# A change to a kernel

A Trainium2 kernel in raw Bass. Each change is traced through the code before it is run; then its result is given, and at the end why.

## The inputs

From the reference program:

~~~python
D_MODEL = 1024
BATCH = 1
SEQ = 512
DEPTH = 2
DEC_BATCH = 1
DEC_SEQ = 32
PAST_LEN = 1024
CHUNK = 64
HEAD_DIM = 64
A_HEADS = D_MODEL // 256
A_V_DIM = 2 * HEAD_DIM
A_WIDTH = A_HEADS * A_V_DIM
R_HEADS = D_MODEL // 256
R_KEY_DIM = HEAD_DIM
R_V_DIM = HEAD_DIM
R_WIDTH = R_HEADS * R_V_DIM
C_WIDTH = D_MODEL // 4
CONV_WIDTH = 31
MIX_WIDTH = A_WIDTH + R_WIDTH + C_WIDTH
_IN_COLS = [A_HEADS * 2 * HEAD_DIM, A_HEADS * 2 * HEAD_DIM, A_WIDTH,
            R_HEADS * R_KEY_DIM, R_HEADS * R_KEY_DIM, R_WIDTH, R_WIDTH, 2 * C_WIDTH]
IN_WIDTH = sum(_IN_COLS)
IN_SPLITS = [sum(_IN_COLS[:i + 1]) for i in range(len(_IN_COLS) - 1)]
N_BUCKETS = 32
MAX_DISTANCE = 128
Q_BLOCK = 128
ROPE_BASE = 10000.0
N_EXPERTS = 16
N_GROUPS = 4
EXPERTS_PER_GROUP = N_EXPERTS // N_GROUPS
TOP_K = 2
D_EXPERT = 512
PLE_DIM = 256
ALPHA = (2 * DEPTH) ** 0.25
BETA = (8 * DEPTH) ** -0.25
LN_EPS = 1e-5
NEG_INF = -1e30
kernel_name = "hybrid_streaming_encoder_step"
~~~

The reference program's inputs, by name, type and shape:

~~~text
x_prompt: float32 [1, 512, 1024]
x_sample: float32 [1, 32, 1024]
p_prompt: float32 [2, 1, 512, 256]
p_sample: float32 [2, 1, 32, 256]
cache_k: float32 [2, 1, 1024, 4, 128]
cache_v: float32 [2, 1, 1024, 4, 128]
state_ret: float32 [2, 1, 4, 64, 64]
state_conv: float32 [2, 1, 30, 256]
ln_emb_g: float32 [1024]
ln_emb_b: float32 [1024]
rel_bias: float32 [32, 4]
w_router: float32 [1024, 16]
b_router: float32 [16]
w_in: float32 [2, 1024, 3072]
lam_q1: float32 [2, 64]
lam_k1: float32 [2, 64]
lam_q2: float32 [2, 64]
lam_k2: float32 [2, 64]
subln_g: float32 [2, 128]
dw_w: float32 [2, 31, 256]
dw_b: float32 [2, 256]
conv_ln_g: float32 [2, 256]
conv_ln_b: float32 [2, 256]
w_out: float32 [2, 1024, 1024]
ln1_g: float32 [2, 1024]
ln1_b: float32 [2, 1024]
w_exp_gate: float32 [2, 16, 1024, 512]
w_exp_up: float32 [2, 16, 1024, 512]
w_exp_down: float32 [2, 16, 512, 1024]
ln2_g: float32 [2, 1024]
ln2_b: float32 [2, 1024]
w_ple_gate: float32 [2, 1024, 1024]
b_ple_gate: float32 [2, 1024]
w_ple_proj: float32 [2, 256, 1024]
~~~

## The kernel

This version passes the check below. Parts that the changes do not touch are left out, as marked.

~~~python
from contextlib import ExitStack
import numpy as np
import concourse.bass as bass
from concourse import mybir
F32 = mybir.dt.float32
I32 = mybir.dt.int32
BF16 = mybir.dt.bfloat16
ALU = mybir.AluOpType
ACT = mybir.ActivationFunctionType
X = mybir.AxisListType.X
P = 128
D = 1024
DEPTH = 2
SEQ, DEC = 512, 32
TOK = SEQ + DEC
TILES = 5
# ... lines 17 to 23 left out
NE = 16
FF = 512
PLE = 256
KC = D // P
# ... lines 28 to 33 left out
MAXROUND = -(-MAXTILE // 2)
# ... lines 35 to 46 left out
def pieces(u):
    return PIECES[u:] if u == ATT_STEPS - 1 else PIECES[u:u + 1]
ROWS = [P] * 4 + [DEC]
def span(t):
# ... lines 51 to 57 stand in the diff
    for t in range(TILES):
        keys += [("in", 2, t)] + [("x0", t + 1, a) for a in range(2) if t + 1 < TILES]
    keys += [("hw",)]
    for g in (5, 0, 1):
        keys += [("in", g, b, half) for b in FEATURE_BLOCKS[g] for half in range(2)]
    keys += [("ktok", t) for t in range(TILES)]
    keys += [("convT", t) for t in range(TILES)] + [("tail",)]
    keys += [("rqkT", t) for t in range(TILES)]
    keys += [("kv", 0), ("kv", 1)]
    for t in range(TILES):
# ... lines 68 to 94 stand in the diff
UNITS += [("ck", 0), ("ck", 1), ("cv", 0), ("cv", 1)]
UNITS += [("wo", n, k) for n in range(2) for k in range(2)]
BEFORE_BLOCKS = len(UNITS)
UNITS += [("pg", n, k) for n in range(2) for k in range(2)]
UNIT_AT = {u: (n % SLOTS, n // SLOTS) for n, u in enumerate(UNITS)}
SLOT_USES = len(UNITS) // SLOTS
assert len(UNITS) % SLOTS == 0
BLOCK_UNITS = [("gate", 0), ("gate", 1), ("up", 0), ("up", 1), ("down", 0), ("down", 1)]
# ... lines 103 to 109 stand in the diff
def constants():
    c = {}
    c["ident"] = np.eye(P, dtype=np.float32)
    c["before"] = np.triu(np.ones((P, P)), 1).astype(np.float32)
# ... lines 114 to 117 left out
    bucket = np.where(rel > 0, 16, 0) + np.where(n < 8, n, np.minimum(large, 15))
# ... lines 119 to 149 left out
def encoder_step(nc, a, o, c):
    ctx = ExitStack()
    with ctx:
# ... lines 153 to 160 left out
        xT = sb("xT", [P, KC, TOK])
        bias_p = sb("bias_p", [P, H, 512])
        bias_s = sb("bias_s", [P, NKEY])
        region = sb("region", [P, 23552])
# ... lines 165 to 172 left out
        at = 0
        qT, at = part(at, H, TOK)
        mixT = [qT[:, kc, :] for kc in range(4)] + [xT[:, kc, :] for kc in range(4, KC)]
        kT, at = part(at, H, TOK)
        v_tok, at = part(at, TILES, 512)
        samp0 = at
        rqk, at = part(at, TILES, 512)
        rvg, at = part(at, TILES, 512)
        rqkT, at = part(at, 4, TOK)
        samp1 = at
        conv_at = at
        uT, at = part(at, 2, UPAD)
        cT, at = part(at, 2, UOUT)
        zero_at = at
        pbuf, at = part(at, 3, 2, 512)
        inner = region[:, at - 3072:at - 3072 + 2560].rearrange("p (t h i) -> p t h i", t=TILES, h=4)
        soft0 = at
        pT, at = part(at, 2, 512)
        o_tok, at = part(at, 2, 512)
# ... lines 192 to 194 left out
        c_tok, at = part(at, TILES, CH)
        assert at <= 23552, at
        at = samp0 + TILES * 512
        sp, at = part(at, 2, NKEY)
        spT, at = part(at, 9, P)
        so, at = part(at, 2, P)
        assert at <= samp1
        emb_lnp, _ = part(0, 2, D)
        sg, at = part(0, 512)
        hb, at = part(at, 512)
        hT, at = part(at, 4, P)
        gt, _ = part(0, D)
        assert at <= H * TOK
        back, after_back = part(H * TOK, SLOTS, 4 * 512)
        back = back.rearrange("p s (c n) -> p s c n", c=4)
        lnp, at = part(H * TOK, 2, D)
        bple, at = part(at, D)
        assert at <= H * TOK + 4096
        yg, at = part(H * TOK + 4096, 4, 2 * D)
        yg = yg.rearrange("p b (n d) -> p b n d", n=2)
        assert at == after_back
        wp, at = part(H * TOK + 8192, 2, D)
        prow, at = part(at, TILES, PLE)
        assert at <= after_back
        plp, at = part(after_back, TILES, D)
        lnp1, _ = part(after_back, 2, D)
        ye_at = at
# ... lines 222 to 228 stand in the diff
        flat = xT[:].rearrange("p c t -> p (c t)")
        xe = flat[:, 0:D]
        xeT = flat[:, D:2 * D].rearrange("p (c r) -> p c r", c=KC)
        hits, _ = part(512, 2 * TILES, MAXROUND)
        marks = region[:, 672:832].bitcast(BF16).rearrange("p (i n) -> p i n", i=2 * TILES)
        hot = region[:, 1536:2176].bitcast(BF16).rearrange("p (i n) -> p i n", i=2 * TILES)
        at = 2 * D
        b_rows, at = part(at, 3, 512)
        boh, at = part(at, NREL)
        relb, at = part(at, H)
        assert at <= zero_at
        zero, _ = part(zero_at, D)
        ident = sb("ident", [P, P])
# ... lines 242 to 244 left out
        before = sb("before", [P, P])
# ... lines 246 to 251 left out
        w_rt = sb("w_rt", [P, KC, NE])
# ... lines 253 to 278 left out
        slots = sb("slots", [P, MAXROUND], I32)
        seat = sb("seat", [P, 1], I32)
# ... lines 281 to 288 left out
        full = [sem(f"bank_full{i}") for i in range(8)]
# ... lines 290 to 306 left out
        ple_in = sem("ple_in")
# ... lines 308 to 319 left out
        x1_ready = sem("x1_ready")
        x2_ready = sem("x2_ready")
        root_ask = sem("root_ask")
        root_got = sem("root_got")
# ... lines 324 to 369 left out
        rt_exp = sem("router_exp")
        rt_max = sem("router_max")
# ... lines 372 to 375 left out
        xe_full = sem("xe_full")
# ... lines 377 to 396 left out
        pe_pass = sem("pe_pass")
        ve_pass = sem("ve_pass")
        sc_pass = sem("sc_pass")
        def use(key):
            return WHERE[key][0]
        def B(key):
            return bank[WHERE[key][0]]
        def taken(l, key):
            b, n = WHERE[key]
            return l * BANK_USES[b] + n
# ... lines 407 to 415 left out
        def _(sp_):
            e = sp_
            def hold(signal, count):
                e.wait_ge(signal, count)
                e.sem_inc(sp_pass, 1)
# ... lines 421 to 436 left out
            def released(l, u):
                if u[0] == "ck":
                    return ck_full[1], H * (l + 1)
                if u[0] == "cv":
                    return so_full, l + 1
# ... lines 442 to 448 stand in the diff
                    key = ("in", u[1], 4)
                return full[use(key)], taken(l, key) + 1
            for l in range(DEPTH):
                L = bass.ds(l, 1)
                def unit(u):
# ... lines 454 to 456 left out
                    elif n < SLOTS:
                        hold(ring_free, l + 1)
                    elif n < BEFORE_BLOCKS:
                        hold(*released(l, UNITS[n - SLOTS]))
                    if u[0] == "in":
                        src = one(w_in[:, L, u[2], :, u[1], :])
                    elif u[0] == "wo":
# ... lines 464 to 529 left out
                def early(name, n, lane):
                    s = BLOCK_SLOT[(name, n)]
                    if lane == 0:
                        e.dma_start(ring[:, s, :, :], weights(name, n, bass.ds(l * NE, 1))).then_inc(b_full[s], 16)
                    else:
                        e.dma_start(back[:, UNIT_ROOM[(name, n)], :, :], weights(name, n, bass.ds(l * NE + NE - 1, 1))).then_inc(z_full[s], 16)
                hold(out_v, 16 * TILES * (l + 1))
                hold(out_k, 16 * TILES * (l + 1) + 1)
                hold(ss_full, H * (l + 1))
                e.dma_start(lnp1[:, 0, :], a["ln1_g"][L].to_broadcast([P, D])).then_inc(ln1p_in, 16)
                e.dma_start(lnp1[:, 1, :], a["ln1_b"][L].to_broadcast([P, D])).then_inc(ln1p_in, 16)
                for n in range(2):
                    early("gate", n, 1)
                hold(soT_done, l + 1)
                e.dma_start(wp, a["w_ple_proj"].rearrange("l (c p) n -> p l c n", p=P)[:, L].rearrange("p l c n -> p (l c) n")).then_inc(ple_in, 16)
                e.dma_start(prow[:, 0:4, :], a["p_prompt"].rearrange("l b (t p) c -> p (l b) t c", p=P)[:, L].rearrange("p l t c -> p (l t) c")).then_inc(ple_in, 16)
                e.dma_start(prow[0:DEC, 4, :], a["p_sample"][L, 0].rearrange("l t c -> (l t) c")).then_inc(ple_in, 16)
                for n in range(2):
# ... lines 548 to 568 stand in the diff
                    front = bass.ds(l * NE + entry(0, k, 0, NE - 1), 1)
                    last = bass.ds(l * NE + entry(1, k, 0, NE - 1), 1)
                    new_front = entry(2, k, 0, 1)
                    new_last = entry(3, k, 0, 1)
                    for n in range(2):
                        s = BLOCK_SLOT[(name, n)]
                        read = {"gate": (gate_read, gate_full), "up": (up_read, up_full), "down": dn_full}[name][n]
                        hold(read, base + k + 1)
                        e.dma_start(ring[:, s, :, :], weights(name, n, front), cond=new_front).then_inc(b_full[s], 16)
                        e.dma_start(back[:, UNIT_ROOM[(name, n)], :, :], weights(name, n, last), cond=new_last).then_inc(z_full[s], 16)
                for name in ("gate", "up", "down"):
                    for n in range(2):
                        hold(b_full[BLOCK_SLOT[(name, n)]], 16 * (base + l + 1))
                        hold(z_full[BLOCK_SLOT[(name, n)]], 16 * (base + l + 1))
                    if name != "down":
# ... lines 584 to 611 left out
        def _(pl):
# ... lines 613 to 620 left out
            pl.iota(iota[:], [[1, P]], base=0, channel_multiplier=0, allow_small_or_imprecise_dtypes=True)
            pl.iota(token[:, 0, :].rearrange("p (n t) -> p n t", n=2), [[0, 2], [1, TILES]], base=0, channel_multiplier=0, allow_small_or_imprecise_dtypes=True)
            pl.iota(token[:, 1, :], [[0, 2 * TILES]], base=0, channel_multiplier=1, allow_small_or_imprecise_dtypes=True).then_inc(token_ready, 1)
# ... lines 624 to 626 left out
            pl.dma_start(BP.ap(), bass.AP(BS, REL0 - (SEQ - 1), [[NREL, H], [0, P], [1, PWIDE]])).then_inc(bias_spread, 16)
            pl.dma_start(BD.ap(), bass.AP(BS, 0, [[NREL, H], [0, DEC], [1, SWIDE]])).then_inc(bias_spread, 16)
            pl.wait_ge(bias_spread, 32)
            pl.dma_start(bias_p[:], bass.AP(BP, P - 1, [[PWIDE - 1, P], [P * PWIDE, H], [1, 512]])).then_inc(bias_in, 16)
            for h in range(H):
                pl.dma_start(bias_s[32 * h:32 * h + 32, :], bass.AP(BD, h * DEC * SWIDE + DEC - 1, [[SWIDE - 1, DEC], [1, NKEY]])).then_inc(bias_in, 16)
            pl.wait_ge(zeroed, 1)
            for n in range(MINROUND, MAXROUND):
                pl.dma_start(ygd[n * P:(n + 1) * P, :], zero).then_inc(y_zeroed, 16)
# ... lines 636 to 653 stand in the diff
                mid = pl.value_load(ctl[0:1, 1:2], min_val=MINROUND - 1, max_val=MAXROUND - 1)
                with pl.Fori(0, mid) as k:
                    pl.wait_ge(xe_turned, base + k + 1 + 1)
                    pl.sem_inc(pool_pass, 1)
                    rows_of(k + 1)
                pl.wait_ge(y_out, 16 * (base + mid + 1) + 1)
                pl.sem_inc(pool_pass, 1)
                for t in range(TILES):
                    if t == 4:
                        root(root_no(l, ("ln2", 0)), 1)
                        pl.wait_ge(yg_used, TILES * l + 1)
                        pl.sem_inc(pool_pass, 1)
                    for n in range(2):
                        pl.indirect_dma_start(out=yg[0:ROWS[t], t % 4, n, :], out_offset=None, in_=ygd,
                                              in_offset=bass.IndirectOffsetOnAxis(ap=idx[0:ROWS[t], n, t:t + 1], axis=0)).then_inc(yg_full[t % 4][n], 16)
# ... lines 669 to 671 left out
        def rows_out(pe, l, i):
            pe.wait_ge(o_done, 4 * l + i + 1 + 1)
            for h in range(H):
                m = pe.transpose(bank[6 + i % 2][:, h * P:(h + 1) * P], o_tok[:, i % 2, h * P:(h + 1) * P], ident[:])
            m.then_inc(oT_full, 1)
        def sample_sum(pe, out, chunks, rows, weights):
            pe.sem_inc(pe_pass, 1)
            for kc in chunks:
                for c in range(4):
                    m = pe.matmul(out[DEC * c:DEC * c + DEC, 0:P], rows(kc), weights(kc)[:, c * P:(c + 1) * P], start=kc == 0, stop=kc == KC - 1)
            return m
        @block.tensor
        def _(pe):
            def room(l, key):
                b = use(key)
                pe.wait_ge(free[b], taken(l, key) + 1)
# ... lines 688 to 694 stand in the diff
                    if t == 4:
                        pe.sem_inc(pe_pass, 1)
                    for q in range(4):
                        m = pe.transpose(B(key)[:, q * ROWS[t]:(q + 1) * ROWS[t]],
                                         x[0:ROWS[t], t, (4 * s + q) * P:(4 * s + q + 1) * P],
                                         ident[0:ROWS[t], 0:ROWS[t]])
                    m.then_inc(full[use(key)], 1)
# ... lines 702 to 707 left out
            with pe.Fori(0, DEPTH) as l:
                turn_tile(l, "x0", x_ready, 0)
                for t in range(TILES):
# ... lines 711 to 714 left out
                    if t == 4:
                        m = sample_sum(pe, B(key), range(KC), lambda kc: xT[:, kc, SEQ:TOK], lambda kc: slot(("in", 2, kc // 4))[:, kc % 4, :])
                        m.then_inc(full[use(key)], 1)
                        break
                    for kc in range(KC):
# ... lines 720 to 723 left out
                        if kc == KC - 1:
                            m.then_inc(full[use(key)], 1)
# ... lines 726 to 730 left out
                pe.sem_inc(pe_pass, 1)
                for s in range(2):
                    m = pe.transpose(B(("hw",))[:, s * HD:(s + 1) * HD], hw[:, s * P:(s + 1) * P], ident[0:HD, 0:HD])
                m.then_inc(full[use(("hw",))], 1)
                for g in (5, 0, 1):
                    units = [("in", g, 0), ("in", g, 1)]
                    for n, b in enumerate(FEATURE_BLOCKS[g]):
                        for half in range(2):
                            room(l, ("in", g, b, half))
                        for kc in range(KC):
                            if n == 0 and kc % 4 == 0:
                                pe.wait_ge(w_full[UNIT_AT[units[kc // 4]][0]], 16 * (loads(l, units[kc // 4]) + 1))
                            w = slot(units[kc // 4])[:, kc % 4, b * P:(b + 1) * P]
                            for half in range(2):
                                key = ("in", g, b, half)
                                m = pe.matmul(B(key)[:, 0:HALF], w, xT[:, kc, half * HALF:(half + 1) * HALF], start=kc == 0, stop=kc == KC - 1)
                                if kc == KC - 1:
                                    m.then_inc(full[use(key)], 1)
                for half in range(2):
                    turned(l, ("in", 1, 3, half))
                for t in range(TILES):
# ... lines 752 to 755 left out
                    m.then_inc(full[use(key)], 1)
                pe.wait_ge(conv_done, l + 1)
                for t in range(TILES):
# ... lines 759 to 763 left out
                    m.then_inc(full[use(key)], 1)
# ... lines 765 to 768 left out
                m.then_inc(full[use(("tail",))], 1)
# ... lines 770 to 823 left out
                for t in range(TILES):
# ... lines 825 to 828 left out
                    if t == 4:
                        pe.sem_inc(pe_pass, 1)
# ... lines 831 to 833 left out
                    m.then_inc(full[use(key)], 1)
# ... lines 835 to 837 left out
                for n, tiles in ((0, range(4)), (1, [4])):
# ... lines 839 to 845 left out
                    m.then_inc(full[use(key)], 1)
                for t in range(TILES):
                    for b in range(2):
# ... lines 849 to 852 left out
                        if t == 4:
                            pe.sem_inc(pe_pass, 1)
# ... lines 855 to 858 left out
                        m.then_inc(full[use(key)], 1)
                pe.wait_ge(r_done, l + 1)
                for t in range(TILES):
                    state = t if t < 4 else 5
                    for b in range(2):
# ... lines 864 to 866 left out
                        if t == 4:
                            pe.sem_inc(pe_pass, 1)
                        for q in range(2):
                            m = pe.matmul(B(key)[0:ROWS[t], q * HD:(q + 1) * HD], rqkT[r, q, span(t)], rst[r, state, q, :], start=True, stop=True)
                        m.then_inc(full[use(key)], 1)
# ... lines 872 to 874 left out
                    if t == 4:
                        pe.sem_inc(pe_pass, 1)
# ... lines 877 to 879 left out
                    m.then_inc(full[use(key)], 1)
                turned(l, ("rqkT", 4))
                turned(l, ("ro", 4))
                for h in range(H):
# ... lines 884 to 893 left out
                    for n in range(2):
                        pe.wait_ge(ck_done[n], H * l + h + 1)
                        pe.sem_inc(pe_pass, 1)
# ... lines 897 to 904 left out
                for n, (rows, t) in enumerate(TURNS):
# ... lines 906 to 912 left out
                    if t == 4:
                        pe.sem_inc(pe_pass, 1)
                    for s in range(2):
                        m = pe.transpose(bank[5 + n % 2][:, s * ROWS[t]:(s + 1) * ROWS[t]], src[0:ROWS[t], t, s * P:(s + 1) * P], ident[0:ROWS[t], 0:ROWS[t]])
                    m.then_inc(mt_full, 1)
# ... lines 918 to 929 stand in the diff
                    if t == 4:
                        m = sample_sum(pe, B(key), range(KC), lambda kc: mixT[kc][:, SEQ:TOK], lambda kc: slot(("wo", n, kc // 4))[:, kc % 4, :])
                        m.then_inc(full[use(key)], 1)
                        return
                    for kc in range(KC):
                        u = ("wo", n, kc // 4)
                        if t == 0 and kc % 4 == 0:
                            pe.wait_ge(w_full[UNIT_AT[u][0]], 16 * (loads(l, u) + 1))
                        m = pe.matmul(B(key)[0:ROWS[t], :], mixT[kc][:, span(t)], slot(u)[:, kc % 4, :], start=kc == 0, stop=kc == KC - 1)
                    m.then_inc(full[use(key)], 1)
                assert [use(("wo", t, n)) for t, n in ((0, 0), (0, 1), (1, 0))] == [5, 6, 7]
                pe.wait_ge(mt_done, len(TURNS) * (l + 1))
                product(0, 0)
# ... lines 943 to 953 left out
                for h in range(H):
                    hs = slice(DEC * h, DEC * h + DEC)
                    for kb in range(9):
                        if kb < 8:
                            vv = slot(("cv", kb // 4))[:, kb % 4, h * VD:(h + 1) * VD]
                            pp = spT[:, kb, hs]
                        else:
                            vv = v_tok[0:DEC, 4, h * VD:(h + 1) * VD]
                            pp = spT[0:DEC, kb, hs]
                        m = pe.matmul(bank[3][hs, 0:VD], pp, vv, start=kb == 0, stop=kb == 8)
                m.then_inc(so_full, 1)
                product(1, 0)
                pe.wait_ge(so_done, l + 1)
# ... lines 967 to 989 stand in the diff
                        pe.sem_inc(pe_pass, 1)
                    for s in range(2):
                        m = pe.transpose(B(key)[:, s * ROWS[t]:(s + 1) * ROWS[t]], prow[0:ROWS[t], t, s * P:(s + 1) * P], ident[0:ROWS[t], 0:ROWS[t]])
                    m.then_inc(full[use(key)], 1)
                def project(t):
                    turned(l, ("pT", t))
                    for n in range(2):
                        key = ("pp", t, n)
                        room(l, key)
# ... lines 999 to 1006 stand in the diff
                n = NE * TILES
                pe.matmul(B(key)[:, 0:n], before[:], rt[:, 0, :], start=True, stop=False)
# ... lines 1009 to 1016 stand in the diff
                    if i % TILES == 0:
                        pe.wait_ge(seated, 2 * l + i // TILES + 1)
                    m = pe.matmul(B(key)[:, 0:2 * MAXROUND], hot[:, i, :], marks[:, i, :], start=i == 0, stop=i == 2 * TILES - 1)
                m.then_inc(full[use(key)], 1)
                project(TILES - 1)
                turned(l, ("rank",))
                turned(l, ("seat",))
                turned(l, ("pp", 4, 1))
                pe.wait_ge(routed, l + 1)
                pe.sem_inc(pe_pass, 1)
                base = pe.value_load(ctl[0:1, 0:1], min_val=0, max_val=MAXROUND * (DEPTH - 1))
                mid = pe.value_load(ctl[0:1, 1:2], min_val=MINROUND - 1, max_val=MAXROUND - 1)
                front, last = slice(0, HALFROWS), slice(HALFROWS, P)
                def turn_rows(k):
                    pe.wait_ge(xe_full, 16 * (base + k + 1))
# ... lines 1032 to 1034 left out
                def here(k, name, n):
                    s = BLOCK_SLOT[(name, n)]
                    pe.wait_ge(b_full[s], 16 * (base + l + k + 2))
                    pe.wait_ge(z_full[s], 16 * (base + l + k + 2))
                def into_expert(k, name, b, used, read, done):
                    pe.wait_ge(used, base + k + 1)
                    for kc in range(KC):
                        u = (name, kc // 4)
                        if kc % 4 == 0:
                            if name == "gate":
                                pe.wait_ge((xeT_low, xeT_high)[kc // 4], base + k + 1)
                            here(k, name, kc // 4)
                            pe.sem_inc(pe_pass, 1)
# ... lines 1048 to 1056 left out
                def turn_hidden(k):
                    pe.wait_ge(h_done, base + k + 1 + 1)
# ... lines 1059 to 1061 left out
                def down(k):
                    pe.wait_ge(hT_done, 2 * (base + k + 1))
                    pe.wait_ge(ye_done, 2 * (base + k) + 1)
                    for n in range(2):
                        u = ("down", n)
                        here(k, *u)
                        pe.sem_inc(pe_pass, 1)
# ... lines 1069 to 1084 left out
                pe.wait_ge(ye_done, 2 * (base + mid + 1) + 1)
                turn_tile(l, "x2", x2_ready, 0)
                for t in range(TILES):
                    turned(l, ("x2", t, 0))
                    turned(l, ("x2", t, 1))
                    for n in range(2):
                        key = ("pg", t, n)
                        room(l, key)
                        if t == 4:
                            m = sample_sum(pe, B(key), range(KC), lambda kc: xT[:, kc, SEQ:TOK], lambda kc: slot(("pg", n, kc // 4))[:, kc % 4, :])
                            m.then_inc(full[use(key)], 1)
# ... lines 1096 to 1101 left out
                        m.then_inc(full[use(key)], 1)
# ... lines 1103 to 1105 left out
                pe.wait_ge(full[use(key)], taken(l, key) + 1)
                pe.sem_inc(ring_free, 1)
# ... lines 1108 to 1121 left out
        def gates(sc, l, t):
            for n in range(2):
                sc.wait_ge(pg_sum, 2 * (TILES * l + t) + n + 1)
                sc.activation(gt[0:ROWS[t], n * 512:(n + 1) * 512], gt[0:ROWS[t], n * 512:(n + 1) * 512], ACT.Sigmoid).then_inc(pg_sig, 1)
        @block.scalar
        def _(sc):
            def filled(l, key):
                sc.wait_ge(full[use(key)], taken(l, key) + 1)
            def take(l, key, dst, src, func=ACT.Copy):
                filled(l, key)
                sc.activation(dst, src, func).then_inc(free[use(key)], 1)
            def quad(ap, r):
                return ap[:, 0:4 * r].rearrange("p (q r) -> p q r", q=4)
            sc.dma_start(ident[:], c["ident"]).then_inc(ident_in, 16)
            for dst, src in ((boh[0:32], c["bucket"]), (relb[0:32], a["rel_bias"])):
                sc.dma_start(dst, src).then_inc(biasc_in, 16)
            for signal in (*free, ring_free, out_k, out_c, o_done, silu_done, h_done, ye_done, y_out, gate_full, up_full, gate_read, up_read, *dn_full, xe_turned):
                sc.sem_inc(signal, 1)
# ... lines 1140 to 1145 left out
            with sc.Fori(0, DEPTH) as l:
# ... lines 1147 to 1166 left out
                sc.activation(lam[:, 2:4], lam[:, 0:2], ACT.Exp).then_inc(lam_got, 1)
# ... lines 1168 to 1174 left out
                for t in range(TILES):
# ... lines 1176 to 1179 left out
                    sc.sem_inc(c_copied, 1)
                n_att = len(UNITS_ATT)
                def rows_in(i):
                    sc.wait_ge(oT_full, 4 * l + i + 1)
                    sc.activation(qT[:, :, span(i)], quad(bank[6 + i % 2], P), ACT.Copy).then_inc(oT_done, 1)
                for u in range(ATT_STEPS):
# ... lines 1186 to 1202 left out
                    if 2 <= u < n_att + 2:
# ... lines 1204 to 1206 left out
                        sc.activation(pT[:, w % 2, 0:nk], bank[4 + w % 2][:, 0:nk], ACT.Copy).then_inc(pT_done, 1)
# ... lines 1208 to 1226 left out
                for n, (rows, t) in enumerate(TURNS):
                    r, f = ROWS[t], 4 if rows == "ret" else 6
                    sc.wait_ge(mt_full, len(TURNS) * l + n + 1)
                    sc.activation(xT[:, f:f + 2, span(t)], bank[5 + n % 2][:, 0:2 * r].rearrange("p (s r) -> p s r", s=2), ACT.Copy).then_inc(mt_done, 1)
                sc.wait_ge(ss_max, l + 1)
                for m2 in range(2):
                    m = sc.activation(sp[:, m2, :], sp[:, m2, :], ACT.Exp, bias=nmax[:, 0, m2:m2 + 1], accum_out=psm[:, 0, m2:m2 + 1])
# ... lines 1234 to 1239 left out
                sc.activation(qT[:, :, SEQ:TOK], quad(bank[4], DEC), ACT.Copy).then_inc(soT_done, 1)
                def sample_out(name, n):
                    key = (name, 4, n)
                    filled(l, key)
# ... lines 1244 to 1270 stand in the diff
                mid = sc.value_load(ctl[0:1, 1:2], min_val=MINROUND - 1, max_val=MAXROUND - 1)
                def rows_half(k):
                    sc.wait_ge(xe_turned, base + k + 1 + 1)
                    sc.activation(xeT[:, 0:4, :], quad(bank[0], P), ACT.Copy).then_inc(xeT_low, 1)
                def silu(k):
                    sc.wait_ge(gate_full, base + k + 1 + 1)
                    sc.wait_ge(h_done, base + k + 1)
                    sc.activation(sg, bank[2][:, :], ACT.Silu).then_inc(silu_done, 1)
                def hidden_half(k):
                    sc.wait_ge(hT_full, base + k + 1)
                    sc.activation(hT[:, 0:2, :], bank[4][:, 0:2 * P].rearrange("p (q r) -> p q r", q=2), ACT.Copy).then_inc(hT_done, 1)
                def result(k):
                    sc.wait_ge(dn_full[0], base + k + 1 + 1)
                    sc.wait_ge(y_out, 16 * (base + k) + 1)
                    sc.activation(ye[:, 0:512], bank[5][:, :], ACT.Copy).then_inc(ye_done, 1)
                    sc.wait_ge(ye_done, 2 * (base + k + 1) + 1)
                    sc.dma_start(ygd[bass.ds(k * P, P), :], ye).then_inc(y_out, 16)
# ... lines 1288 to 1307 left out
        def _(ve):
            asked = []
            def filled(l, key):
                ve.wait_ge(full[use(key)], taken(l, key) + 1)
# ... lines 1312 to 1322 left out
            def norm(number, t, ready, lnp, first=False):
# ... lines 1324 to 1336 left out
                ve.scalar_tensor_tensor(x[0:r, t, :], x[0:r, t, :], rr[0:r, 0:1], lnp[0:r, 1, :], ALU.mult, ALU.add).then_inc(ready, 1)
# ... lines 1338 to 1354 left out
            with ve.Fori(0, DEPTH) as l:
# ... lines 1356 to 1364 left out
                for s in range(2):
                    for half in range(2):
# ... lines 1367 to 1375 left out
                        ve.sem_inc(free[use(("in", 5, 2 + s, half))], 1)
# ... lines 1377 to 1412 left out
                ve.sem_inc(tail_done, 1)
# ... lines 1414 to 1501 left out
                ve.sem_inc(r_done, 1)
                for t in range(TILES):
# ... lines 1504 to 1510 left out
                    ve.sem_inc(inner_done, 1)
# ... lines 1512 to 1553 left out
                ve.drain()
                ve.tensor_tensor(so[:, 1, :], so[:, 0, :], so[:, 0, :], ALU.mult)
                ve.drain()
                ve.tensor_reduce(sq4[:, 0:1], so[:, 1, :], X, ALU.add)
# ... lines 1558 to 1564 stand in the diff
                        xs = x[0:r, t, n * 512:(n + 1) * 512]
                        if t == 4:
                            ve.wait_ge(sample_ready, 4 * l + n + 1)
                            ve.scalar_tensor_tensor(xs, xs, ALPHA, ye[0:r, n * 512:(n + 1) * 512], ALU.mult, ALU.add)
# ... lines 1569 to 1571 left out
                    norm(root_no(l, ("ln1", t)), t, x1_ready, lnp1)
                ve.wait_ge(ple_in, 16 * 3 * (l + 1))
                def R(i, a=0, b=80):
                    return rt[:, i, a:b]
# ... lines 1576 to 1596 left out
                ve.tensor_tensor(rt[0:DEC, 1, 64:80], B(key)[0:DEC, 64:80], b_rt[0:DEC, :], ALU.add).then_inc(free[use(key)], 1)
# ... lines 1598 to 1600 left out
                ve.tensor_tensor(by(R(1), NE), by(R(1), NE), over(R(2, 0, 5), NE), ALU.subtract).then_inc(rt_max, 1)
                ve.wait_ge(rt_exp, l + 1)
# ... lines 1603 to 1676 left out
                for n in range(2):
# ... lines 1678 to 1680 left out
                    ve.sem_inc(seated, 1)
# ... lines 1682 to 1685 left out
                ve.scalar_tensor_tensor(slots[:], R(1, 0, MAXROUND), float(P), R(1, MAXROUND, 2 * MAXROUND), ALU.mult, ALU.add).then_inc(picked, 1)
# ... lines 1687 to 1693 left out
                seat = rt[0:1, 9, 0:2 * MAXROUND].rearrange("p (a b) -> p a b", a=2)
# ... lines 1695 to 1711 left out
                ve.sem_inc(ve_pass, 1)
                base = ve.value_load(ctl[0:1, 0:1], min_val=0, max_val=MAXROUND * (DEPTH - 1))
                mid = ve.value_load(ctl[0:1, 1:2], min_val=MINROUND - 1, max_val=MAXROUND - 1)
                def rows_half(k):
                    ve.wait_ge(xe_turned, base + k + 1 + 1)
                    ve.tensor_copy(xeT[:, 4:8, :], quad(bank[1], P)).then_inc(xeT_high, 1)
                def hidden(k):
                    ve.wait_ge(silu_done, base + k + 1 + 1)
                    ve.wait_ge(up_full, base + k + 1 + 1)
                    ve.tensor_tensor(hb, sg, bank[3][:, :], ALU.mult).then_inc(h_done, 1)
                def hidden_half(k):
                    ve.wait_ge(hT_full, base + k + 1)
                    ve.tensor_copy(hT[:, 2:4, :], bank[7][:, 0:2 * P].rearrange("p (q r) -> p q r", q=2)).then_inc(hT_done, 1)
                def result(k):
                    ve.wait_ge(dn_full[1], base + k + 1 + 1)
                    ve.wait_ge(y_out, 16 * (base + k) + 1)
# ... lines 1728 to 1740 left out
                def gate_add(t):
                    r = ROWS[t]
                    ve.drain()
                    for n in range(2):
                        key = ("pg", t, n)
                        c = slice(n * 512, (n + 1) * 512)
                        if t == 4:
                            ve.wait_ge(sample_ready, 4 * l + 2 + n + 1)
                            ve.tensor_tensor(gt[0:r, c], ye[0:r, c], bple[0:r, c], ALU.add)
                        else:
                            filled(l, key)
                            ve.tensor_tensor(gt[0:r, c], B(key)[0:r, :], bple[0:r, c], ALU.add)
                        ve.drain()
                        ve.sem_inc(pg_sum, 1)
                        if t < 4:
                            ve.sem_inc(free[use(key)], 1)
# ... lines 1757 to 1763 stand in the diff
                for t in range(TILES):
                    r = ROWS[t]
                    b = t % 4
                    for n in range(2):
# ... lines 1768 to 1772 left out
                    norm(root_no(l, ("ln2", t)), t, x2_ready, lnp)
# ... lines 1774 to 1806 left out
~~~

## The check

Each version is built for the chip and then run in the instruction-level simulator with its race detector on. The run must end, and the outputs must be finite and agree with the reference within bounds. A version can fail by a data race, a semaphore race, a deadlock, NaN or inf, wrong values, a read of memory that it has not written, or a refusal by the build. The simulator fills memory that was never written with NaN and refuses most reads of bytes that still belong to an earlier tile.

## Change 1, to the kernel above

~~~diff
--- before.py
+++ after.py
@@ -51,7 +51,10 @@
     return slice(t * P, t * P + ROWS[t])
 FEATURE_BLOCKS = {5: (2, 0, 3, 1), 0: (0, 1, 2, 3), 1: (0, 1, 2, 3)}
 HALF = TOK // 2
-EARLY_PP = 2
+MIX_ORDER = (0, 1, 4, 2, 3)
+MIX_AT = {t: n for n, t in enumerate(MIX_ORDER)}
+LOGIT_BANK = 4
+PLP_AT = (4, 1, 2, 3, 0)
 def bank_plan():
     keys = []
     keys += [("x0", 0, 0), ("x0", 0, 1)]
@@ -68,27 +71,33 @@
         keys += [("ri", t, 0), ("ri", t, 1)]
     for t in range(TILES):
         keys += [("rc", t, 0), ("rc", t, 1), ("ro", t)]
+    def turn(t):
+        return [("x1", t, 0), ("x1", t, 1)]
+    def project(t):
+        return [("pp", t, 0), ("pp", t, 1)]
     late = [None] * 3
-    for t in range(TILES + 1):
-        if t < TILES:
-            late += [("wo", t, 0)] + [("x1", t - 1, a) for a in range(2) if t > 1] + [("wo", t, 1)]
-            late += [("x1", 0, a) for a in range(2) if t == 1]
-        else:
-            late += [("x1", t - 1, 0), ("x1", t - 1, 1)]
-        if t > 0:
-            late += [("logT", t - 1)]
-    late += [("logit",)] + [("pT", t) for t in range(TILES)]
-    late += [("pp", t, n) for t in range(EARLY_PP) for n in range(2)] + [("rank",)]
-    late += [("pp", t, n) for t in range(EARLY_PP, TILES - 1) for n in range(2)] + [("seat",)]
-    late += [("pp", TILES - 1, n) for n in range(2)]
+    late += [("wo", 0, 0), ("wo", 0, 1), ("wo", 1, 0), ("wo", 1, 1), ("wo", 4, 0), ("wo", 4, 1), ("logit",)]
+    late += turn(0) + [("wo", 2, 0)] + turn(1) + [("wo", 2, 1)] + turn(4) + [("wo", 3, 0), ("wo", 3, 1)] + turn(2)
+    late += [("pT", t) for t in range(TILES)] + project(0) + turn(3)
+    late += project(1) + project(2) + [("rank",)] + project(3) + [("seat",)] + project(4)
     late += [("x2", 0, 0), ("x2", 0, 1)]
     for t in range(TILES):
         late += [("pg", t, 0)] + [("x2", t + 1, a) for a in range(2) if t + 1 < TILES] + [("pg", t, 1)]
     where, used = {}, [0] * 8
-    for n, key in enumerate(keys + late, 7):
+    n, held = 7, False
+    for key in keys + late:
+        if key == ("logit",):
+            held, b = True, LOGIT_BANK
+        else:
+            if held and n % 8 == LOGIT_BANK:
+                n += 1
+            b = n % 8
+            n += 1
         if key is not None:
-            where[key] = (n % 8, used[n % 8])
-            used[n % 8] += 1
+            where[key] = (b, used[b])
+            used[b] += 1
+        if key == ("x1", MIX_ORDER[-1], 1):
+            held = False
     return where, used
 WHERE, BANK_USES = bank_plan()
 UNITS = [("in", g, k) for g in GROUPS for k in range(2)]
@@ -103,7 +112,7 @@
 BLOCK_SLOT = {u: (BEFORE_BLOCKS + n) % SLOTS for n, u in enumerate(BLOCK_UNITS)}
 UNIT_ROOM = {u: n for n, u in enumerate(BLOCK_UNITS)}
 ROOTS = ["conv"] + [("att", i) for i in range(4)] + ["ret", "samp"]
-ROOTS += [("ln1", t) for t in range(TILES)] + [("ln2", t) for t in range(TILES)]
+ROOTS += [("ln1", t) for t in MIX_ORDER] + [("ln2", t) for t in range(TILES)]
 ROOT_AT = {k: n for n, k in enumerate(ROOTS)}
 TURNS = [(rows, t) for rows in ("conv", "ret") for t in range(TILES)]
 UNITS_ATT = [(i, h) for i in range(4) for h in range(H)]
@@ -222,7 +231,6 @@
         ye, at = part(at, D)
         pleT, _ = part(ye_at, 2, TOK)
         at = ye_at + 2 * TOK
-        lgT = region[0:NE, at + 16 * 80:at + 16 * 80 + TOK]
         rt, at = part(at, 24, 80)
         assert at <= 23552, at
         before_tile = rt[:, 19:21, :].rearrange("p a b -> p (a b)")[:, 0:NE * (TILES + 1)]
@@ -442,7 +450,7 @@
                 if u[0] == "in" and u[1] in g_full:
                     return g_full[u[1]], TILES * (l + 1)
                 if u[0] == "wo":
-                    key = ("wo", 4, 1)
+                    key = ("wo", 3, 1)
                 elif u[1] in FEATURE_BLOCKS:
                     key = ("in", u[1], FEATURE_BLOCKS[u[1]][-1], 1)
                 else:
@@ -548,21 +556,22 @@
                     early("gate", n, 0)
                 for n in range(2):
                     early("up", n, 1)
-                key = ("wo", 4, 0)
+                key = ("wo", 3, 0)
                 hold(full[use(key)], taken(l, key) + 1)
                 for n in range(2):
                     early("up", n, 0)
-                key = ("wo", 4, 1)
+                key = ("wo", 3, 1)
                 hold(full[use(key)], taken(l, key) + 1)
                 for n in range(2):
                     early("down", n, 0)
-                key = ("pp", 4, 1)
-                hold(full[use(key)], taken(l, key) + 1)
-                for n in range(2):
-                    early("down", n, 1)
                 hold(routed, l + 1)
                 base = e.value_load(ctl[0:1, 0:1], min_val=0, max_val=MAXROUND * (DEPTH - 1))
                 mid = e.value_load(ctl[0:1, 1:2], min_val=MINROUND - 1, max_val=MAXROUND - 1)
+                key = ("pp", 4, 1)
+                hold(full[use(key)], taken(l, key) + 1)
+                hold(xe_full, 16 * (base + 1))
+                for n in range(2):
+                    early("down", n, 1)
                 def entry(table, k, lo, hi):
                     return e.value_load(ctl[0:1, bass.ds(2 + table * MAXROUND + k, 1)], min_val=lo, max_val=hi)
                 def part_of(name, k):
@@ -636,18 +645,20 @@
             with pl.Fori(0, DEPTH) as l:
                 for key in ROOTS[:7]:
                     root(root_no(l, key), 20 if key == "ret" else 5 if key == "conv" else 1 if key == "samp" else 4)
-                for t in range(TILES):
+                for t in MIX_ORDER:
                     root(root_no(l, ("ln1", t)), 1)
                 pl.wait_ge(picked, l + 1)
                 pl.sem_inc(pool_pass, 1)
                 def rows_of(k):
                     pl.tensor_copy(seat[:], slots[:, bass.ds(k, 1)])
                     pl.drain()
+                    rows_at(seat[:])
+                def rows_at(seat):
                     pl.indirect_dma_start(out=xe, out_offset=None, in_=xd,
-                                          in_offset=bass.IndirectOffsetOnAxis(ap=seat[:], axis=0)).then_inc(xe_full, 16)
+                                          in_offset=bass.IndirectOffsetOnAxis(ap=seat, axis=0)).then_inc(xe_full, 16)
                 pl.wait_ge(x1_out, 16 * TILES * (l + 1))
                 pl.sem_inc(pool_pass, 1)
-                rows_of(0)
+                rows_at(slots[:, 0:1])
                 pl.wait_ge(routed, l + 1)
                 pl.sem_inc(pool_pass, 1)
                 base = pl.value_load(ctl[0:1, 0:1], min_val=0, max_val=MAXROUND * (DEPTH - 1))
@@ -688,7 +699,7 @@
             def turned(l, key):
                 pe.wait_ge(free[use(key)], taken(l, key) + 1 + 1)
             def turn_tile(l, name, ready, t):
-                pe.wait_ge(ready, TILES * l + t + 1)
+                pe.wait_ge(ready, TILES * l + (MIX_AT[t] if name == "x1" else t) + 1)
                 for s in range(2):
                     key = (name, t, s)
                     room(l, key)
@@ -918,12 +929,14 @@
                 def logits(t):
                     for s in range(2):
                         turned(l, ("x1", t, s))
-                    key = ("logT", t)
-                    room(l, key)
+                    key = ("logit",)
+                    if t == MIX_ORDER[0]:
+                        room(l, key)
                     pe.sem_inc(pe_pass, 1)
                     for kc in range(KC):
-                        m = pe.matmul(B(key)[0:NE, 0:ROWS[t]], w_rt[:, kc, :], xT[:, kc, span(t)], start=kc == 0, stop=kc == KC - 1)
-                    m.then_inc(full[use(key)], 1)
+                        m = pe.matmul(B(key)[0:ROWS[t], NE * t:NE * t + NE], xT[:, kc, span(t)], w_rt[:, kc, :], start=kc == 0, stop=kc == KC - 1)
+                    if t == MIX_ORDER[-1]:
+                        m.then_inc(full[use(key)], 1)
                 def product(t, n):
                     key = ("wo", t, n)
                     room(l, key)
@@ -967,23 +980,7 @@
                 pe.transpose(bank[4][:, 0:P], so[:, 0, :], ident[:]).then_inc(soT_full, 1)
                 pe.wait_ge(soT_done, l + 1)
                 product(1, 1)
-                turn_tile(l, "x1", x1_ready, 0)
-                logits(0)
-                for t in range(2, TILES):
-                    product(t, 0)
-                    turn_tile(l, "x1", x1_ready, t - 1)
-                    product(t, 1)
-                    logits(t - 1)
-                turn_tile(l, "x1", x1_ready, TILES - 1)
-                logits(TILES - 1)
-                turned(l, ("logT", TILES - 1))
-                room(l, ("logit",))
-                pe.sem_inc(pe_pass, 1)
-                for t in range(TILES):
-                    m = pe.transpose(B(("logit",))[0:ROWS[t], NE * t:NE * t + NE], lgT[:, span(t)], ident[0:NE, 0:NE])
-                m.then_inc(full[use(("logit",))], 1)
-                pe.wait_ge(ple_in, 16 * 3 * (l + 1))
-                for t in range(TILES):
+                def turn_prow(t):
                     key = ("pT", t)
                     room(l, key)
                     if t == 4:
@@ -999,8 +996,28 @@
                         for s in range(2):
                             m = pe.matmul(B(key)[0:ROWS[t], :], pleT[:, s, span(t)], wp[:, s, n * 512:(n + 1) * 512], start=s == 0, stop=s == 1)
                         m.then_inc(full[use(key)], 1)
-                for t in range(EARLY_PP):
-                    project(t)
+                product(4, 0)
+                product(4, 1)
+                turn_tile(l, "x1", x1_ready, 0)
+                product(2, 0)
+                logits(0)
+                turn_tile(l, "x1", x1_ready, 1)
+                product(2, 1)
+                logits(1)
+                turn_tile(l, "x1", x1_ready, 4)
+                product(3, 0)
+                logits(4)
+                product(3, 1)
+                turn_tile(l, "x1", x1_ready, 2)
+                pe.wait_ge(ple_in, 16 * 3 * (l + 1))
+                for t in range(TILES):
+                    turn_prow(t)
+                logits(2)
+                project(0)
+                turn_tile(l, "x1", x1_ready, 3)
+                logits(3)
+                project(1)
+                project(2)
                 pe.wait_ge(assigned, l + 1)
                 key = ("rank",)
                 room(l, key)
@@ -1009,8 +1026,7 @@
                 pe.matmul(B(key)[:, 0:n], ones[:], before_tile[:, 0:n], start=False, stop=True)
                 m = pe.matmul(B(key)[:, n:n + NE], ones[:], before_tile[:, n:n + NE], start=True, stop=True)
                 m.then_inc(full[use(key)], 1)
-                for t in range(EARLY_PP, TILES - 1):
-                    project(t)
+                project(3)
                 key = ("seat",)
                 room(l, key)
                 for i in range(2 * TILES):
@@ -1244,27 +1260,29 @@
                     quarters(sc, ye[0:DEC, n * 512:(n + 1) * 512], B(key)).then_inc(free[use(key)], 1)
                     sc.drain()
                     sc.sem_inc(sample_ready, 1)
-                for t in range(TILES):
-                    if t == 3:
-                        sample_out("wo", 0)
+                def x1_turned(t):
                     for s in range(2):
                         key = ("x1", t, s)
                         take(l, key, xT[:, 4 * s:4 * s + 4, span(t)], quad(B(key), ROWS[t]))
                     sc.dma_start(xd[t * P:t * P + ROWS[t], :], x[0:ROWS[t], t, :]).then_inc(x1_out, 16)
-                    if t == 3:
-                        sample_out("wo", 1)
-                    key = ("logT", t)
-                    take(l, key, lgT[:, span(t)], B(key)[0:NE, 0:ROWS[t]])
-                sc.wait_ge(rt_max, l + 1)
-                sc.activation(rt[:, 3, :], rt[:, 1, :], ACT.Exp).then_inc(rt_exp, 1)
+                def projected(t):
+                    for n in range(2):
+                        key = ("pp", t, n)
+                        take(l, key, plp[0:ROWS[t], PLP_AT[t], n * 512:(n + 1) * 512], B(key)[0:ROWS[t], :])
+                for n in range(2):
+                    sample_out("wo", n)
+                for t in MIX_ORDER[:-1]:
+                    x1_turned(t)
                 for t in range(TILES):
                     key = ("pT", t)
                     r = ROWS[t]
                     take(l, key, pleT[:, :, span(t)], B(key)[:, 0:2 * r].rearrange("p (s r) -> p s r", s=2))
-                for t in range(TILES):
-                    for n in range(2):
-                        key = ("pp", t, n)
-                        take(l, key, plp[0:ROWS[t], t, n * 512:(n + 1) * 512], B(key)[0:ROWS[t], :])
+                projected(0)
+                x1_turned(MIX_ORDER[-1])
+                sc.wait_ge(rt_max, l + 1)
+                sc.activation(rt[:, 3, :], rt[:, 1, :], ACT.Exp).then_inc(rt_exp, 1)
+                for t in range(1, TILES):
+                    projected(t)
                 sc.wait_ge(routed, l + 1)
                 sc.sem_inc(sc_pass, 1)
                 base = sc.value_load(ctl[0:1, 0:1], min_val=0, max_val=MAXROUND * (DEPTH - 1))
@@ -1558,7 +1576,7 @@
                 root_of(root_no(l, "samp"), sq4[:, 0:1], 1, 1.0 / VD)
                 ve.scalar_tensor_tensor(so[:, 0, :], so[:, 0, :], rr[:, 0:1], subg[:], ALU.mult, ALU.mult).then_inc(so_done, 1)
                 ve.wait_ge(ln1p_in, 32 * (l + 1))
-                for t in range(TILES):
+                for t in MIX_ORDER:
                     r = ROWS[t]
                     for n in range(2):
                         key = ("wo", t, n)
@@ -1757,7 +1775,7 @@
                     for n in range(2):
                         c = slice(n * 512, (n + 1) * 512)
                         ve.wait_ge(pg_sig, 2 * (TILES * l + t) + n + 1)
-                        ve.tensor_tensor(gt[0:r, c], gt[0:r, c], plp[0:r, t, c], ALU.mult)
+                        ve.tensor_tensor(gt[0:r, c], gt[0:r, c], plp[0:r, PLP_AT[t], c], ALU.mult)
                     ve.drain()
                     ve.tensor_tensor(x[0:r, t, :], x[0:r, t, :], gt[0:r, :], ALU.add).then_inc(x_ready, 1)
                 ve.wait_ge(ln2p_in, 48 * (l + 1))
~~~

### Trace

1. The hunks in order.
   - Constants: `MIX_ORDER`, `MIX_AT`, `LOGIT_BANK`, `PLP_AT`; `EARLY_PP` goes.
   - `bank_plan`: the late keys are reordered, `logT` goes, `logit` is pinned to bank 4, and bank 4 is skipped until `("x1", 3, 1)`.
   - `ROOTS`: ln1 roots in mix order.
   - `lgT` is removed.
   - Sync: `released` and the early loads key on `("wo", 3, n)`; the lane-1 `down` loads move behind `routed` and `xe_full`.
   - Pool: ln1 roots in mix order; the round 0 gather takes `slots[:, 0:1]`.
   - Tensor: `turn_tile` count, `logits`, product order, `turn_prow`, projections.
   - Scalar: `sample_out` first, `x1_turned`, `projected`, later Exp.
   - Vector: ln1 loop in mix order; plp read through `PLP_AT`.

2. Banks by hand. The kept assert puts wo00, wo01, wo10 at 5, 6, 7. Then wo11=0, wo40=1, wo41=2, logit=4. Next x1(0)=3,5 (4 skipped), wo20=6, x1(1)=7,0, wo21=1, x1(4)=2,3, wo30=5, wo31=6, x1(2)=7,0, pT=1,2,3,5,6, pp0=7,0, x1(3)=1,2. The hold ends: pp1=3,4, pp2=5,6, rank=7, pp3=0,1, seat=2, pp4=3,4, x2(0)=5,6, pg00=7.

3. Does the tensor code take rooms in that order? After `product(1, 1)`: product 4,0; 4,1; turn 0; product 2,0; logits(0), which takes bank 4; turn 1; 2,1; turn 4; 3,0; 3,1; turn 2; five `turn_prow`; project(0); turn 3; project 1, 2; rank; project(3); seat; project(4). Per bank the order is the plan's. Bank 4 holds logit, pp11, pp41, in that order on both sides. Each use still has one free: wo40 and wo41 in `sample_out`, x1, pT and pp in `take`, logit in the tile-4 add.

4. Can a room wait form a cycle? wo20 (6) needs wo01, freed by vector at tile 0. wo21 (1) needs wo40, freed by scalar's first work. x1(1,1) (0) needs wo11. x1(4,0) (2) needs wo41. pT3 (5) and pT4 (6) need wo30 and wo31, freed at vector's tile 3, which needs only those products and roots. x1(3) needs pT0 and pT1, taken by scalar before `projected(0)` and `x1_turned(3)`. pp11 (4) needs logit, completed by `logits(3)` ahead of project(1). Rank (7) needs pp00, freed before the Exp wait. Scalar's wait on `rt_max` needs `logits(3)`, which needs only x1(3) turned, already done. No cycle.

5. Unplanned uses of the moved banks. Bank 3 held the sample output; tensor passes `pe.wait_ge(so_done, l + 1)` before bank 3 is reused. Bank 4 held soT; `pe.wait_ge(soT_done, l + 1)` stands before `product(1, 1)`. Banks 1 and 2 now receive wo40 and wo41 earlier. The sample score lines are left out, but vector's `so_done` and the `spT` inputs come after scores have been consumed. Before experts, `turned(("pp", 4, 1))` covers all scalar takes, and turned rank and seat cover vector's.

6. Is the logit accumulation legal? Out is `[0:ROWS[t], 16t:16t+16]`, stationary `xT[:, kc, span(t)]` (128 or 32 columns), moving `w_rt[:, kc, :]` (16). K=128, and M=128 or 32 matches the output rows. Five groups share bank 4. The Trainium skill's PSUM page warns that a second `first_mm` spoils an open group, since it clears bits over the whole bank and quadrants. Here each group runs kc 0..7 to its end before the next starts, and clearing leaves data intact. The held bank keeps every other writer out. The increment sits on tile 3's last matmul, and matmuls complete in program order. Tile 4 fills rows 0..31 at columns 64:80; the reader is `B(key)[0:DEC, 64:80]`.

7. Is xT valid for each logits call? `turned(x1,t,s)` waits for scalar's copy. Copying tile t overwrites xT chunks 4..7 in span(t), mixT data for `product(t, n)` only. The chain wo(t,1), vector, `x1_ready`, transpose, scalar orders the overwrite after both products, for tiles 0, 1, 4, 2 and 3 alike.

8. `x1_ready`: vector increments in order 0,1,4,2,3, so tile 4 is count 3, tile 2 count 4, tile 3 count 5. `MIX_AT` gives 2, 3, 4 plus one. x0 and x2 retain t. Roots: `ROOTS`, pool and vector all use the same order; 7 front roots and ln2 indices stay.

9. `ye` against `pleT`: both start at `ye_at`. Scalar writes ye by `sample_out` for n=0,1 (sample_ready 4l+1, 4l+2); vector reads at tile 4, the third. Could pleT overwrite it early? Scalar reaches pT only after `x1_turned(4)` and `x1_turned(2)`, whose full signals follow the norm of tile 4. Ordered. The earlier ye write itself follows wo40 full, hence `so_done`, after prompt attention stopped using pbuf and pT.

10. `lnp1` against plp: yg's assert gives after_back = 2176+4096+8192 = 14464. lnp1 covers 14464..16512, plp slots 0 and 1. `projected(0)` runs before the last norm; does it destroy lnp1? It writes `PLP_AT[0]` = 4, floats 18560..19584. Tile 1 goes to slot 1 and tile 4 to slot 0, both after `x1_turned(3)`, which implies the last norm's lnp1 read. The permutation is one-to-one and `gate_add` reads the same mapping.

11. Weight rings. The n=0 products run 0,1,4,2,3, so wo(3,0) is last; n=1 likewise ends with wo(3,1). BLOCK_SLOT places up in the ring slots of wo n=0 and down in n=1's, so the changed holds match. Lane-1 down goes to back rooms 4 and 5, floats 10368..14464, over wp and prow; the hold on pp(4,1) full is kept. Does the added `hold(xe_full, 16 * (base + 1))` stick? Pool's first gather waits only `picked` and `x1_out`, neither needing lane-1 down; base is loaded after `routed`. PE needs down only after gate and up. Later gathers increment only after round 0 has been turned, so the threshold means round 0.

12. Pool: `slots[:, 0:1]` is I32, written by vector with `picked` attached, awaited by pool. It is a `[P, 1]` offset in SBUF, as `idx[..., t:t+1]` is. The dropped copy and drain protected only `seat`; round 1 still copies and drains. xe aliases xT, yet `picked` follows full logits, so no logits read is pending.

13. `ple_in`: the three loads are issued after `soT_done` and before the hold on wo(3,0), so tensor's earlier wait ends. Each of pT0..4 is copied before project(t) passes `turned(pT, t)`. The removed lgT was region space inside rt, with its only printed writer and reader removed. hits, marks and hot lie over qT, written by vector after the logits, thus after every product.

14. Layer 2: each room count is `BANK_USES` plus index, and one free per use keeps counts in step. The x2/pg order is only shifted in bank number, with `ye_done` ahead of it.

15. The riskiest new access is scalar's write of tile 0's projection while lnp1 is live; `PLP_AT = (4, 1, 2, 3, 0)` closes it. Next is the logit bank held across other work, closed by the skip in `bank_plan`. Residual doubt is in omitted sample-score and norm lines. The forecast is that the version passes.

Verdict before the run: it passes the check (chance of passing: 87 in 100).

### Result

The version passed the check. It also gave the right result on a Trainium2 chip.

## Why change 1 passed

A near version failed with a data race:

~~~text
RaceCondition: Single-core race (core 0)
WRITE(region) without proper synchronization with prior op READ(region) which is DVE instruction #401, but this WRITE is only synchronized with DVE instructions through #396.
[cut]
~~~

From that version to this one:

~~~diff
--- before.py
+++ after.py
@@ -55,4 +55,5 @@
 MIX_AT = {t: n for n, t in enumerate(MIX_ORDER)}
 LOGIT_BANK = 4
+PLP_AT = (4, 1, 2, 3, 0)
 def bank_plan():
     keys = []
@@ -1268,5 +1269,5 @@
                     for n in range(2):
                         key = ("pp", t, n)
-                        take(l, key, plp[0:ROWS[t], t, n * 512:(n + 1) * 512], B(key)[0:ROWS[t], :])
+                        take(l, key, plp[0:ROWS[t], PLP_AT[t], n * 512:(n + 1) * 512], B(key)[0:ROWS[t], :])
                 for n in range(2):
                     sample_out("wo", n)
@@ -1775,5 +1776,5 @@
                         c = slice(n * 512, (n + 1) * 512)
                         ve.wait_ge(pg_sig, 2 * (TILES * l + t) + n + 1)
-                        ve.tensor_tensor(gt[0:r, c], gt[0:r, c], plp[0:r, t, c], ALU.mult)
+                        ve.tensor_tensor(gt[0:r, c], gt[0:r, c], plp[0:r, PLP_AT[t], c], ALU.mult)
                     ve.drain()
                     ve.tensor_tensor(x[0:r, t, :], x[0:r, t, :], gt[0:r, :], ALU.add).then_inc(x_ready, 1)
~~~

`projected(0)` now runs on the Scalar engine before `x1_turned(MIX_ORDER[-1])`, so tile 0's projection is written while the Vector engine may still be normalising tile 3.

By the code, `lnp1` and `plp` both start at `after_back`, float 14464. `lnp1` covers 14464..16512, which is `plp` slots 0 and 1. `PLP_AT = (4, 1, 2, 3, 0)` sends the early tile 0 to slot 4, floats 18560..19584. That is clear of `lnp1` and ends where `ye` and `pleT` begin. Tiles 1 and 4, which land in slots 1 and 0, are written after `x1_turned(3)`. That copy depends on the fifth `x1_ready`, attached to tile 3's last norm instruction, which reads `lnp1`. `gate_add` reads through the same one-to-one map.

The near version wrote `plp[0:ROWS[t], t, ...]`, so tile 0 went over `lnp1[:, 0, :]`. Its message reports a WRITE of `region` against a READ by DVE #401, ordered only through #396. The read is likely tile 3's norm reading `lnp1`. #396 is likely the tile 3 residual step that freed the bank of `("wo", 3, 1)`, which `pT` of tile 4 reuses. The message names neither line.

The deciding rule, from the message, is that a write must be ordered after every earlier read of those bytes.

The trace in hindsight. Step 10 decided it: it found the overlap of `lnp1` with slots 0 and 1 and named the map that avoids it. It did not trace who held slot 4's bytes during attention; the pass finds no race there in the simulator.

Step 11 is false in "Pool's first gather waits only `picked` and `x1_out`": the same Pool program first passes the ln1 roots of all five tiles. None of them needs the lane-1 `down` loads, so its conclusion stands.

Step 5 rested on left-out score lines, and step 10 partly on left-out norm lines. The simulator pass settles those doubts for the check; the separate chip run gave the right result.

To carry over. When a projection's copy-out is moved ahead of the last layer norm, compare the byte range of each early destination slot with the norm parameters still being read, and check that the later reader uses the same slot map.
